# A change to a kernel

A Trainium2 kernel in raw Bass. Each change is traced through the code before it is run; then its result is given, and at the end why.

## The inputs

From the reference program:

~~~python
D_MODEL = 1024
BATCH = 1
SEQ = 2048
DEPTH = 2
N_A_LAYERS = DEPTH // 2
N_B_LAYERS = DEPTH - N_A_LAYERS
CONV_WIDTH = 3
N_HEADS = 8
HEAD_DIM = 64
ATT_WIDTH = N_HEADS * HEAD_DIM
Q_BLOCK = 128
RMS_EPS = 1e-6
DEPTH_2 = 1
D_MIX = 1024
POOL_WINDOWS = (2, 4, 8, 16)
POOL_WIDTH = 512
POOL_GROUP = POOL_WIDTH // len(POOL_WINDOWS)
N_KV_HEADS = 2
ATTN_WIDTH = N_HEADS * HEAD_DIM
KV_WIDTH = N_KV_HEADS * HEAD_DIM
N_IDX_HEADS = 8
IDX_DIM = 64
TOPK_MAX = 256
ROPE_THETA = 10000.0
EPS = 1e-6
SPLITS = (POOL_WIDTH, POOL_WIDTH, ATTN_WIDTH, KV_WIDTH, KV_WIDTH, ATTN_WIDTH,
          N_IDX_HEADS * IDX_DIM, IDX_DIM, N_IDX_HEADS)
D_IN_PROJ = 2888
_drawn_inputs = setup_inputs
def setup_inputs(seed=0):
    out = dict(first_inputs(seed))
    for name, value in second_inputs(seed + 1).items():
        if name != "x":
            out[name + "_2"] = value
    return out
def setup_inputs(seed=0):
    import zlib
    import numpy as np
    out = dict(_drawn_inputs(seed))
    spreads = {}
    factors = {'norm_kv': 6.591, 'norm_b': 6.823, 'b_ada_2': 5.373, 'q_norm_w_2': 8.0, 'k_norm_w_2': 8.0}
    for name, (base, spread) in spreads.items():
        noise = np.random.default_rng([zlib.crc32(name.encode()), seed]).standard_normal(out[name].shape)
        drawn = base * np.exp(spread * noise) if base else spread * noise
        out[name] = __import__('jax').numpy.asarray(drawn.astype(out[name].dtype))
    for name, factor in factors.items():
        out[name] = (out[name] * factor).astype(out[name].dtype)
    return out
~~~

## The kernel

This version passes the check below. Parts that the changes do not touch are left out, as marked.

~~~python
import math
import concourse.bass as bass
import numpy as np
from concourse import mybir
from contextlib import ExitStack, contextmanager
F32 = mybir.dt.float32
F32R = mybir.dt.float32r
ALU = mybir.AluOpType
ACT = mybir.ActivationFunctionType
P = 128
SEQ, DM = 2048, 1024
TILES = SEQ // P
KC = DM // P
# ... lines 14 to 18 left out
    def sb(self, name, shape, dt=F32):
        return self.ctx.enter_context(self.nc.sbuf_tensor("s_" + name, shape, dt, side=self.side))
    def ps(self, name, shape, dt=F32):
        return self.ctx.enter_context(self.nc.psum_tensor("p_" + name, shape, dt))
def split_pass_list(w_hi, w_lo, a_hi, a_lo):
    return ((w_hi, a_hi), (w_hi, a_lo), (w_lo, a_hi))
HALF_SEQ = SEQ // 2
PART = HALF_SEQ // 2
KH = KC // 2
MULTS = 7
# ... lines 29 to 37 left out
    for slot, of in ((M.A11_B11, one[0]), (M.A21, two[0]), (M.A22_T4, two[1]), (M.A12_B21, one[1])):
        eng.dma_start(raw[:, slot], of).then_inc(landed, 16)
def phase_norm_x(nc, sem, x, norm_a, w_in_a, ident, xt_hi, xt_lo, x_late, raw, w_in):
    M = Strassen
    PAIRS = TILES // 2
    EACH = PAIRS // 2
    DEEP = 3
    with ExitStack() as ctx:
        al = Alloc(nc, ctx)
# ... lines 47 to 85 left out
        def _(act):
# ... lines 87 to 107 left out
            def hi(i):
# ... lines 109 to 121 left out
        def _(dve):
# ... lines 123 to 139 left out
            def lo(i):
# ... lines 141 to 162 left out
def phase_mixer(nc, sem, w_in_a, conv_a, xt_hi, xt_lo, x_late, raw_first, w_in, y_t, y_out, x, w_out_a, late_raw, space, landed, split):
    M = Strassen
    GROUPS = 2 * KC * 2
    END = GROUPS - 1
    LAG = 3
    LAST = GROUPS // 2 - 1
    with ExitStack() as ctx:
        al = Alloc(nc, ctx)
        raw = [raw_first, al.sb("mx_raw", [P, MULTS + 1, KH, P])]
        w_hi = al.sb("mx_w_hi", [P, MULTS, KH, P], F32R)
        w_lo = al.sb("mx_w_lo", [P, MULTS, KH, P], F32R)
# ... lines 174 to 186 left out
        cw_in, summed, hi_done, lo_done, product = sem("mx_cw_in"), sem("mx_summed"), sem("mx_hi_done"), sem("mx_lo_done"), sem("mx_product")
# ... lines 188 to 451 left out
    def at(name, offset, slot, shape, dt=F32):
        return nc.alloc_sbuf_tensor_at("s_oa_" + name, shape, dt, offset=offset + slot * SLOT)
    return (at("y_raw", at_hi, 0, in_two), at("x", at_lo, 0, [P, 2, DM]), at("w_hi", at_hi, 1, [P, KC, DM], F32R), at("w_lo", at_lo, 1, [P, KC, DM], F32R),
            at("y_hi", at_hi, 5, in_two, F32R), at("y_lo", at_lo, 5, in_two, F32R), at("xn", at_hi, 6, [P, 2, DM]), at("stage", at_lo, 6, in_two, F32R))
def phase_out_a(nc, sem, x, y_t, y_stored, ident, space, landed, split, x1, h_hi, h_lo,
                next_w, next_norms, next_buffers, next_sems):
    DEEP = 2
    with ExitStack() as ctx:
        al = Alloc(nc, ctx)
        y_raw, xin, w_hi, w_lo, y_hi, y_lo, xn, stage = space
# ... lines 462 to 466 left out
        acc = [al.ps(f"oa_acc{j}", [P, DM]) for j in range(DEEP)]
# ... lines 468 to 474 left out
        product, added, squared, rooted = sem("oa_product"), sem("oa_added"), sem("oa_squared"), sem("oa_rooted")
# ... lines 476 to 607 left out
def phase_project(nc, sem, pre, weights, buffers, sems, xt_hi, x_low, out_t, c_in, w_ada, b_ada, mod_row):
    MOD = 3 * DM // 2
    with ExitStack() as ctx:
        al = Alloc(nc, ctx)
        raw, scale, *first = buffers
        w_hi, w_lo = ([of, al.sb(f"{pre}_w_{part}", [P, KC, P], F32R)] for of, part in zip(first, ("hi", "lo")))
# ... lines 614 to 626 left out
        w_in, n_in, scaled, hi_done, lo_done = sems
        product, staged = sem(pre + "_product"), sem(pre + "_staged")
        w_v, base, blocks, tails = [], [], [], []
        at = 0
# ... lines 631 to 684 left out
        def _(act):
            nc.scalar.preload_act_table(ACT.Silu)
            def hi(b, j):
# ... lines 688 to 786 left out
HD = 64
HEADS = 8
# ... lines 789 to 792 left out
def phase_stick(nc, sem, kvqg_t, o_t, ident):
    SCALE = HD ** -0.5
    PAIRS = HEADS // 2
    PIECE = CHUNK
    PIECES = SEQ // PIECE
    DEEP = 3
# ... lines 799 to 802 left out
        _, qb, at, n = units[u]
# ... lines 804 to 827 left out
    with ExitStack() as ctx:
        al = Alloc(nc, ctx)
# ... lines 830 to 845 left out
        k_in, q_in, v_in = ([sem(f"st_{w}_in{g}") for g in range(PIECES)] for w in "kqv")
# ... lines 847 to 850 left out
        turned, p_ready, weighed, o_left = sem("st_turned"), sem("st_p_ready"), sem("st_weighed"), sem("st_o_left")
# ... lines 852 to 1056 left out
def phase_out_b(nc, sem, x1, o_t, kvqg_t, w_out_b, norm_f, mod_row, norm_w, ident, xf, xt_hi, xt_lo):
    AC = HEADS * HD // P
    O_DEEP = 4
    with ExitStack() as ctx:
        al = Alloc(nc, ctx)
        w = al.sb("ob_w", [P, AC, DM])
        o_raw = al.sb("ob_o_raw", [P, O_DEEP, AC, P])
        g_raw = al.sb("ob_g_raw", [P, O_DEEP, AC, P])
# ... lines 1065 to 1079 left out
        acc = [al.ps(f"ob_acc{j}", [P, DM]) for j in range(2)]
# ... lines 1081 to 1086 left out
        gated, product, added, weighted, squared = sem("ob_gated"), sem("ob_product"), sem("ob_added"), sem("ob_weighted"), sem("ob_squared")
        rooted1, inverted1, averaged, rooted2, inverted2, joined = (sem("ob_rooted1"), sem("ob_inverted1"), sem("ob_averaged"),
                                                                    sem("ob_rooted2"), sem("ob_inverted2"), sem("ob_joined"))
        normed, scaled, shifted, transposed, hi_done, lo_done = (sem("ob_normed"), sem("ob_scaled"), sem("ob_shifted"), sem("ob_transposed"),
# ... lines 1091 to 1129 left out
        def _(act):
# ... lines 1131 to 1152 left out
            def hi(t):
# ... lines 1154 to 1165 left out
        def _(dve):
# ... lines 1167 to 1207 left out
            def lo(t):
# ... lines 1209 to 1231 left out
        def _(pe):
            def multiply(t):
                pe.wait_ge(gated, t + 1)
# ... lines 1235 to 1240 left out
                ins.then_inc(product, 1)
# ... lines 1242 to 1255 left out
WINDOWS = (2, 4, 8, 16)
HALO = max(WINDOWS)
IDX_HEADS = 8
TOP = 256
KV_HEADS = 2
ROW_U, ROW_GP, ROW_Q, ROW_K, ROW_V, ROW_GA, ROW_QI, ROW_KI, ROW_WI = (int(r) for r in np.cumsum([0, 512, 512, 512, 128, 128, 512, 512, 64]))
D_PROJ = ROW_WI + IDX_HEADS
ROT_Q, ROT_K, ROT_QI, ROT_KI, ROT_ROWS = 0, 512, 640, 1152, 1216
ORDER = [0, 1, 4, 6, 8, 10, 12, 14, 15, 13, 11, 9, 7, 5, 3, 2]
FIRST_SELECTING = next(b for b in range(TILES) if P * (ORDER[b] + 1) > TOP)
KEY_PIECES = {"index": ((0, 1024), (1024, 1536), (1536, 2048)), "attend": ((0, 256), (256, 1024), (1024, 1536), (1536, 2048))}
class AttentionSpace:
    def __init__(self, nc, sem):
        self.nc, self.sem = nc, sem
# ... lines 1270 to 1275 stand in the diff
        self.qi_two, self.q_two = (self.ki_qi_q[:, n].rearrange("p (j h n) -> p j h n", j=2, n=P) for n in (2, 3))
# ... lines 1277 to 1287 stand in the diff
            offset = self.nc.sbuf_base
            return offset, left.sb(name, shape, dt)
        from_arg, self.arg = place("sa_arg", [P, 6, SEQ])
        self.out_w += [at(f"s_oc_w_arg{n}", [P, DM], F32R, offset=from_arg + (8 * n + 4) * KB) for n in range(6)]
        from_k, self.k_hi = place("sa_k_hi", [P, KV_HEADS, SEQ], F32R)
# ... lines 1293 to 1300 stand in the diff
        from_place, self.place = place("sa_place", [P, SEQ + 16])
        self.out_m_hi = at("s_oc_m_hi", [P, 2, KC, P], F32R, offset=from_place)
        self.inverse, self.spread, self.o_sb = left.sb("sa_inverse", [P, HEADS]), left.sb("sa_spread", [P, HEADS // 2, P]), left.sb("sa_o", [P, 2, HEADS // 2, P])
        self.o_ps = [left.ps(f"sa_o{j}", [P, HEADS // 2 * P]) for j in range(2)]
        self.weighed, self.inverted, self.inverse_out, self.spread_in, self.divided = (self.sem("sa_" + of) for of in (
# ... lines 1306 to 1312 stand in the diff
    for half, of in enumerate((rot_hi, rot_lo)):
        rows = of[first:first + 512, :].rearrange("(h d) (t n) -> t d h n", d=HD, n=P)
        sp.dma_start(to[half * HD:half * HD + HD, b % 2].bitcast(F32), rows[ORDER[b]]).then_inc(landed[b % 2], 16)
def load_keys(sp, space, kind, piece, rot_hi, rot_lo):
    cols = slice(*KEY_PIECES[kind][piece])
    of = [(ROT_KI, space.ki_hi, space.ki_lo)] if kind == "index" else [(ROT_K + HD * g, space.k_hi[:, g], space.k_lo[:, g]) for g in range(KV_HEADS)]
    landed = (space.ki_in if kind == "index" else space.k_in)[piece]
    for row, hi, lo in of:
        for half in range(2):
            rows = slice(half * HD, half * HD + HD)
            sp.dma_start(hi[rows, cols].bitcast(F32), rot_hi[row:row + HD, cols]).then_inc(landed, 16)
            sp.dma_start(lo[rows, cols].bitcast(F32), rot_lo[row:row + HD, cols]).then_inc(landed, 16)
def phase_project_rotate(nc, sem, w_in, xt_hi, xt_lo, w_pool, pool_scale, q_norm, k_norm, cos_t, sin_t, inv_count, p_t, mix_t, rot_hi, rot_lo, space):
    HALF = SEQ // 2
    WIDTHS = len(WINDOWS)
# ... lines 1328 to 1344 left out
    loads_of, at = {}, 0
# ... lines 1346 to 1348 left out
    def outputs(b):
        kind, first, cols, g = order[b]
        if kind == "pool":
            return [(stage[:, b % 2], mix_t[g * P:g * P + P, :])]
        if kind == "plain":
            return [(stage[:, b % 2], p_t[first:first + P, :])]
        to = {True: ROT_Q + first - ROW_Q, first >= ROW_K: ROT_K + first - ROW_K, first >= ROW_QI: ROT_QI + first - ROW_QI}[True]
        rows = turned_rows[b]
        rest = [(stage[rows:cols, b % 2], p_t[first + rows:first + cols, :])] if rows < cols else []
        return rest + [(rot[0:rows].bitcast(F32), rot_hi[to:to + rows, :]), (stage[0:rows, b % 2], rot_lo[to:to + rows, :])]
    outs_of, stored = {}, [0, 0]
    turned_blocks = {b: n for n, b in enumerate(turned_rows)}
    with ExitStack() as ctx:
        al = Alloc(nc, ctx)
        raw = al.sb("pr_raw", [P, KC, P])
# ... lines 1364 to 1372 stand in the diff
        norms_s = al.sb("pr_norms_s", [P, NORMED])
        eps = al.sb("pr_eps", [P, 1])
        ones = al.sb("pr_ones", [P, P])
        ps = [al.ps(f"pr_ps{j}", [P, SEQ]) for j in range(2)]
        w_loaded, hi_done, lo_done, product, left = sem("pr_w_loaded"), sem("pr_hi"), sem("pr_lo"), sem("pr_product"), sem("pr_left")
        const_in, ones_ready, done, xs_in = sem("pr_const_in"), sem("pr_ones_ready"), sem("pr_chain"), sem("pr_xs_in")
# ... lines 1379 to 1396 left out
        def _(sp):
# ... lines 1398 to 1402 left out
            def load_swapped(b):
                sp.wait_ge(left, b + 1)
# ... lines 1405 to 1411 left out
            sp.dma_start(cos[:], cos_t).then_inc(const_in, 16)
            sp.dma_start(sin[:], sin_t).then_inc(const_in, 16)
            sp.dma_start(inv[:], inv_count.partition_broadcast(P)).then_inc(const_in, 16)
            sp.dma_start(w_mix[:], w_pool.rearrange("g c d -> c g d")).then_inc(const_in, 16)
            with nc.allow_non_contiguous_dma(reason="a few vectors, once"):
                sp.dma_start(scale[:], pool_scale.rearrange("(g p) -> p g", p=P)).then_inc(const_in, 16)
                for n in range(NORMED):
                    w = (q_norm if n < 4 else k_norm).rearrange("(p a) -> p a", a=1)
                    for at in range(0, P, 32):
                        half = at % HD
                        sp.dma_start(norms[at:at + 32, n:n + 1], w[half:half + 32]).then_inc(const_in, 16)
                        sp.dma_start(norms_s[at:at + 32, n:n + 1], w[half ^ 32:(half ^ 32) + 32]).then_inc(const_in, 16)
# ... lines 1424 to 1430 left out
            sp.wait_ge(mixed, WIDTHS)
            for b in range(last_turned - 1, last_turned + 1):
                sp.wait_ge(out_done[b % 2], 16 * outs_of[b])
            for j in range(2):
                sp.dma_start(space.wi_raw[j][:], p_t[ROW_WI:ROW_WI + IDX_HEADS, j * HALF:j * HALF + HALF]).then_inc(space.wi_in, 16)
# ... lines 1436 to 1441 stand in the diff
            nc.gpsimd.memset(ones[:], 0.0).then_inc(ones_ready, 1)
            pool.wait_ge(ones_ready, 2)
            for h in range(2):
                nc.gpsimd.memset(ones[h * HD:h * HD + HD, h * HD:h * HD + HD], 1.0).then_inc(ones_ready, 1)
            for b in range(B):
# ... lines 1447 to 1450 left out
                pool.wait_ge(left, b + 1)
# ... lines 1452 to 1456 left out
        def _(act):
            nc.scalar.preload_act_table(ACT.Sqrt)
            def split(b):
                cols = order[b][2]
                act.wait_ge(w_loaded, 16 * (b + 1))
                if b >= 2:
                    act.wait_ge(product, b - 1)
                nc.scalar.activation(w_hi[:, b % 2, :, 0:cols], raw[:, :, 0:cols], ACT.Copy).then_inc(hi_done, 1)
            def leave(b):
                cols = order[b][2]
                act.wait_ge(product, b + 1)
# ... lines 1468 to 1470 left out
                nc.scalar.activation(stage[0:cols, b % 2], ps[b % 2][0:cols], ACT.Silu if gate else ACT.Copy).then_inc(left, 1)
                if b in norms_of:
                    wide_free(act, b)
                    act.wait_ge(left, b + 1)
                    nc.scalar.activation(wide[:], stage[:, b % 2], ACT.Square).then_inc(squared, 1)
            def behind(b):
                if b in norms_of:
                    act.wait_ge(summed, norms_of[b] + 1)
                    nc.scalar.activation(wide[:], ps[b % 2][:], ACT.Sqrt, bias=eps[:], scale=1.0 / HD).then_inc(rooted, 1)
# ... lines 1480 to 1506 left out
        def _(dve):
# ... lines 1508 to 1516 left out
            def rotate(b):
                kind, _, _, norm = order[b]
# ... lines 1519 to 1591 left out
        def _(pe):
# ... lines 1593 to 1602 left out
            for b in range(B):
# ... lines 1604 to 1620 left out
                ins.then_inc(product, 1)
# ... lines 1622 to 1629 left out
def phase_select_attend(nc, sem, p_t, rot_hi, rot_lo, bit_int, bit_val, half_powers, rank_row, inverse_t, mix_t, ident, space, w_out):
    GROUP, WIDE = 512, 1024
# ... lines 1632 to 1638 left out
    EIGHT = 8
    SAMPLE = 4
    BEST = 2 * EIGHT
    PAIRS = HEADS // 2
    SLOTS = TILES * PAIRS
    CHUNKS = SEQ // GROUP
    P_DEEP, R_DEEP, DEEP, BANKS = 3, 3, 3, 4
    PAD, MARK = 1.25, -1.0
    AHEAD = 3
    LEAD = 1.6
    blocks = range(TILES)
    selecting = [qb for qb in blocks if P * (ORDER[qb] + 1) > TOP]
# ... lines 1651 to 1657 stand in the diff
        return [(at, min(GROUP, keys(qb) - at)) for at in range(0, keys(qb), GROUP)]
    def sums(qb):
        return [(at, min(WIDE, keys(qb) - at)) for at in range(0, keys(qb), WIDE)]
    def groups_of(s):
        return parts(s // PAIRS)
    def place_of(qb):
        return qb - first_selecting
    def sampled_of(qb):
        return (keys(qb) - P) // SAMPLE
# ... lines 1667 to 1675 left out
        qb, pair = divmod(s, PAIRS)
        ahead = [("attend", qb, 2 * pair + side, m) for side in range(2) for m in range(len(parts(qb)))]
        timed += [(s - LEAD + (n + 0.5) / len(ahead), p) for n, p in enumerate(ahead)]
    for s in range(-1, SLOTS):
        index = [("index", qb, 2 * pair + side, m) for qb, pair in indexed_in(s) for side in range(2) for m in range(len(parts(qb)))]
# ... lines 1681 to 1683 left out
    number = {p: n for n, p in enumerate(products)}
    units = [(s, g) for s in range(SLOTS) for g in range(len(groups_of(s)))]
    unit_of = {unit: u for u, unit in enumerate(units)}
# ... lines 1687 to 1694 left out
    for kind, qb, h, m in products:
        kept_in = relus if kind == "index" else masks
        kept_in[qb, h, m] = len(kept_in)
    adds = {}
    for qb, h, m in relus:
# ... lines 1700 to 1713 left out
        return min(qb for qb in blocks if keys(qb) > chunk * GROUP)
# ... lines 1715 to 1728 left out
    with ExitStack() as ctx:
        al = Alloc(nc, ctx)
# ... lines 1731 to 1733 left out
        qi_two, q_two, relu, score, place = space.qi_two, space.q_two, space.relu, space.score, space.place
# ... lines 1735 to 1785 left out
        ki_in, qi_in, q_in, k_in, v_in = space.ki_in, space.qi_in, space.q_in, space.k_in, [sem(f"sa_v_in{n}") for n in range(2)]
        bits_in, consts_set = sem("sa_bits_in"), sem("sa_consts_set")
        v_turned, v_left, wi_turned, wi_left = sem("sa_v_turned"), sem("sa_v_left"), sem("sa_wi_turned"), sem("sa_wi_left")
        product, relu_done, scored, causal = sem("sa_product"), sem("sa_relu_done"), sem("sa_scored"), sem("sa_causal")
# ... lines 1790 to 1795 left out
        masked, raised, turned, p_ready = sem("sa_masked"), sem("sa_raised"), sem("sa_turned"), sem("sa_p_ready")
# ... lines 1797 to 1801 left out
        def _(sp):
            def load_q(qb):
                if qb >= 2:
                    sp.wait_ge(product, number["attend", qb - 2, HEADS - 1, len(parts(qb - 2)) - 1] + 1)
                load_queries(sp, q_two, q_in, qb, ROT_Q, rot_hi, rot_lo)
            def load_qi(qb):
                if place_of(qb) >= 2:
                    sp.wait_ge(product, number["index", qb - 2, HEADS - 1, len(parts(qb - 2)) - 1] + 1)
                load_queries(sp, qi_two, qi_in, qb, ROT_QI, rot_hi, rot_lo)
            def bring_inverse(qb):
                sp.wait_ge(inverted, qb + 1)
                with nc.allow_non_contiguous_dma(reason="one value of each query and head"):
                    sp.dma_start(inverse_t.rearrange("h q -> q h"), inverse[:]).then_inc(inverse_out, 16)
                sp.wait_ge(inverse_out, 16 * (qb + 1))
                if qb:
                    sp.wait_ge(divided, qb)
                for side in range(2):
                    sp.dma_start(spread[side * HD:side * HD + HD], inverse_t.rearrange("(c s) q -> s c q", s=2)[side].partition_broadcast(HD)).then_inc(spread_in, 16)
            def load_values(chunk):
                if chunk >= 2:
# ... lines 1822 to 1847 stand in the diff
                if qb + 2 < TILES:
                    load_q(qb + 2)
                for chunk in range(2, CHUNKS):
                    if qb == max(0, first_with(chunk) - 3):
                        load_values(chunk)
        @block.gpsimd
        def _(pool):
# ... lines 1855 to 1860 left out
            for qb in selecting:
                nc.gpsimd.memset(even[:, qb:qb + 1], float(keys(qb) - 2 * TOP) + 0.5).then_inc(consts_set, 1)
# ... lines 1863 to 1907 left out
            def find_rank(b):
                i = place_of(b)
                then(nc.gpsimd.tensor_scalar(is_rank[:], ranks[:], short[:, 0:1], None, ALU.is_equal))
                half = BEST // 2
# ... lines 1912 to 1944 left out
        def _(act):
# ... lines 1946 to 1954 left out
            def rectify(qb, h, m):
                n, half = parts(qb)[m][1], m % 2 * GROUP
# ... lines 1957 to 1961 left out
            def leave(u, side):
# ... lines 1963 to 1967 left out
                nc.scalar.activation(prob[:, u % P_DEEP, side, 0:w], turn[turn_of["prob", u, side] % 2][:, 0:w], ACT.Copy).then_inc(p_ready, 1)
            def sample(b):
                i, n = place_of(b), sampled_of(b)
                act.wait_ge(scored, scores_made(b))
                if i:
                    act.wait_ge(meant, i)
                nc.scalar.activation(junk_a[:, 0:n], score[:, b % AHEAD, 0:keys(b) - P:SAMPLE], ACT.Copy, accum_out=sample_sum[:]).then_inc(sampled, 1)
# ... lines 1975 to 1997 left out
                nc.scalar.activation(go_a[:], c, ACT.Sign, scale=-1.0, bias=even[:, b:b + 1]).then_inc(turned_up, 1)
                act.wait_ge(turned_up, done + 1)
                nc.scalar.activation(guess[:, j, k + 1:k + 2], go_a[:], ACT.Identity, scale=width[:, j, k + 1:k + 2], bias=at).then_inc(turned_up, 1)
            def leave_values(chunk):
                act.wait_ge(v_turned, chunk + 1)
# ... lines 2003 to 2013 stand in the diff
            act.wait_ge(wi_turned, 1)
            nc.scalar.activation(w_idx[:], turn[turn_of["weights",] % 2][:, 0:TILES * IDX_HEADS].rearrange("p (t h) -> p t h", h=IDX_HEADS), ACT.Copy,
                                 scale=HD ** -0.5 * IDX_HEADS ** -0.5 * SMALL).then_inc(wi_left, 1)
            act.wait_ge(consts_set, 1 + len(selecting) + first_selecting)
            for u in range(-1, U):
# ... lines 2019 to 2021 left out
                for kind, qb, h, m in share(u):
                    if kind == "index":
# ... lines 2024 to 2045 left out
            for t in range(2):
                act.wait_ge(space.out_gated, t + 1)
                nc.scalar.activation(space.out_m_hi[:, t], space.out_m[:, t], ACT.Copy).then_inc(space.out_m_hi_done, 1)
        @block.vector
        def _(dve):
# ... lines 2051 to 2114 left out
            def best_eight(b, nth):
                i, of = place_of(b), slice(nth * EIGHT, nth * EIGHT + EIGHT)
# ... lines 2117 to 2124 left out
            def mark_eight(b, nth):
                i, of, whole = place_of(b), slice(nth * EIGHT, nth * EIGHT + EIGHT), place[:, 0:keys(b) + BEST]
# ... lines 2127 to 2182 left out
            def invert(qb):
                dve.wait_ge(raised, HEADS * (qb + 1))
                if qb:
                    dve.wait_ge(inverse_out, 16 * qb)
                nc.vector.reciprocal(inverse[:], total[:, qb % 2]).then_inc(inverted, 1)
            def divide(qb):
                dve.wait_ge(weighed, unit_of[PAIRS * (qb + 1) - 1, len(parts(qb)) - 1] + 1)
                dve.wait_ge(spread_in, 32 * (qb + 1))
                if qb >= 2:
                    dve.wait_ge(o_out[qb % 2], 16 * (qb // 2))
# ... lines 2193 to 2199 stand in the diff
                if u >= 0:
                    while waiting:
                        add_score(*waiting.pop(0))
                    if first_step(u, 3):
                        invert(block_of(u))
                    if in_quarter(u, 2, 1) and to_select(u, 1):
                        dve.wait_ge(bits_in, 64)
                        check_selection(to_select(u, 1))
                for kind, qb, h, m in share(u):
                    if kind == "attend":
# ... lines 2210 to 2238 left out
                if first_step(u, PAIRS - 1) and qb == LAST:
                    for t in range(2):
                        dve.wait_ge(space.out_m_in[t], 48)
                        nc.vector.tensor_tensor(space.out_m[:, t], space.out_m[:, t], space.out_g[:, t], ALU.mult).then_inc(space.out_gated, 1)
            for t in range(2):
                dve.wait_ge(space.out_m_hi_done, t + 1)
                nc.vector.tensor_tensor(space.out_m_lo[:, t], space.out_m[:, t], space.out_m_hi[:, t].bitcast(F32), ALU.subtract).then_inc(space.out_m_lo_done, 1)
        @block.tensor
        def _(pe):
            pe.wait_ge(space.wi_in, 32)
# ... lines 2249 to 2259 left out
            pieces_in = {"index": 0, "attend": 0}
            def scores(kind, qb, h, m):
                n = number[kind, qb, h, m]
                at, width = parts(qb)[m]
                if h == 0 and m == 0:
                    if kind == "index":
# ... lines 2266 to 2272 stand in the diff
                    was, b, head, part = products[n - BANKS]
                    if was == "index":
                        pe.wait_ge(relu_done, relus[b, head, part] + 1)
                    else:
                        pe.wait_ge(masked, masks[b, head, part] + 1)
                q = (qi_two if kind == "index" else q_two)[:, qb % 2, h, :]
# ... lines 2279 to 2284 stand in the diff
            def turn_free(i):
                if i < 2:
                    return
                kind, *of = turns[i - 2]
                if kind == "prob":
                    pe.wait_ge(p_ready, 2 * of[0] + of[1] + 1)
                elif kind == "weights":
                    pe.wait_ge(wi_left, 1)
                else:
                    pe.wait_ge(v_left, of[0] + 1)
            def turn_over(u, side):
# ... lines 2296 to 2302 left out
                ins.then_inc(turned, 1)
            def weigh(u):
# ... lines 2305 to 2307 left out
                kv = pair // (PAIRS // KV_HEADS)
# ... lines 2309 to 2329 left out
                if u >= 1:
                    weigh(u - 1)
            weigh(U - 1)
def gated_rows(mix_t, p_t):
    return [of.rearrange("(k p) (t n) -> t p k n", p=P, n=P) for of in (mix_t, p_t[ROW_GP:ROW_GP + 512, :], p_t[ROW_GA:ROW_GA + 512, :])]
# ... lines 2335 to 2349 stand in the diff
        y_out = [sem(f"oc_y_out{j}") for j in range(DEEP)]
        gate_in, product, scaled, added = sem("oc_gate_in"), sem("oc_product"), sem("oc_scaled"), sem("oc_added")
        m_v, gp_v, ga_v = gated_rows(mix_t, p_t)
        x_v = xf.rearrange("(t p) d -> t p d", p=P)
        y_v = out.rearrange("(t p) d -> t p d", p=P)
        o_v = mix_t[POOL:, :].rearrange("(c p) (t n) -> t p c n", p=P, n=P)
        block = ctx.enter_context(nc.Block())
        @block.sync
        def _(sp):
            with nc.allow_non_contiguous_dma(reason="one value of each query and head"):
# ... lines 2360 to 2362 left out
            for side in range(2):
                sp.dma_start(space.spread[side * HD:side * HD + HD], inverse_t.rearrange("(c s) q -> s c q", s=2)[side].partition_broadcast(HD)).then_inc(spread_in, 16)
# ... lines 2365 to 2367 left out
            sp.dma_start(o_v[ORDER[LAST]], space.o_sb[:, LAST % 2]).then_inc(o_out[LAST % 2], 16)
            for j in range(2):
                sp.wait_ge(o_out[j], 16 * (TILES // 2))
            for t in range(TILES):
                j = t % DEEP
                if t + DEEP < TILES:
                    sp.wait_ge(m_lo_done, t + 1)
                    sp.dma_start(m_raw[:, j], m_v[t + DEEP]).then_inc(m_in[j], 16)
                    sp.dma_start(g_raw[:, j, 0:HALF], gp_v[t + DEEP]).then_inc(m_in[j], 16)
                    sp.dma_start(g_raw[:, j, HALF:], ga_v[t + DEEP]).then_inc(m_in[j], 16)
                if t < LAST:
# ... lines 2379 to 2381 left out
                    sp.dma_start(xin[:, j], x_v[t + DEEP]).then_inc(x_in[j], 16)
            for half in range(2):
                cols = slice(half * 512, half * 512 + 512)
                sp.wait_ge(added, LAST + half + 1)
                sp.dma_start(y_v[LAST][:, cols], y[:, LAST % DEEP, cols]).then_inc(y_out[LAST % DEEP], 16)
            sp.wait_ge(y_out[(LAST - 1) % DEEP], 16 * TILES // DEEP)
# ... lines 2388 to 2393 stand in the diff
                act.wait_ge(product, 2 * (t - DEEP) + 2)
                nc.scalar.activation(m_hi[:, j], m_raw[:, j], ACT.Copy).then_inc(m_hi_done, 1)
        @block.vector
        def _(dve):
            def split(t):
                j = t % DEEP
                dve.wait_ge(m_in[j], 48 * (t // DEEP))
                nc.vector.tensor_tensor(m_raw[:, j], m_raw[:, j], g_raw[:, j], ALU.mult).then_inc(gated, 1)
                dve.wait_ge(gated, t + 1)
                dve.wait_ge(m_hi_done, t + 1)
                nc.vector.tensor_tensor(m_lo[:, j], m_raw[:, j], m_hi[:, j].bitcast(F32), ALU.subtract).then_inc(m_lo_done, 1)
            def finish(t, half, cols):
                j, nth = t % DEEP, t + half if t == LAST else t
                dve.wait_ge(product, 2 * t + (half + 1 if t == LAST else 2))
                if t >= DEEP:
                    dve.wait_ge(y_out[j], 16 * (t // DEEP))
                nc.vector.tensor_tensor(y[:, j, cols], acc[j][:, cols], gate[:, cols], ALU.mult).then_inc(scaled, 1)
# ... lines 2411 to 2416 stand in the diff
            dve.wait_ge(gate_in, 16)
            for t in range(LAST):
                finish(t, 0, slice(0, DM))
                if t + DEEP < TILES:
                    split(t + DEEP)
            for half in range(2):
# ... lines 2423 to 2434 stand in the diff
                        for n, (w, a) in enumerate(split_pass_list(w_hi, w_lo, m_hi, m_lo)):
                            ins = nc.tensor.matmul(acc[j][:, cols], a[:, j, k, :], w[k][:, cols], start=(k == 0 and n == 0), stop=(k == KC - 1 and n == 2))
                    ins.then_inc(product, 1)
def program(nc, a):
    def dram(name, shape):
        return nc.dram_tensor(name, shape, F32, kind="Internal").ap()
    y_t, x1, kvqg_t = dram("d_y_t", [DM, SEQ]), dram("d_x1", [SEQ, DM]), dram("d_kvqg_t", [4 * 512, SEQ])
    h_lo = dram("d_h_lo", [P, KC, SEQ])
    o_t, mod_row, xf = dram("d_o_t", [512, SEQ]), dram("d_mod_row", [3 * DM]), dram("d_xf", [SEQ, DM])
    p_t, mix_t = dram("d_p_t", [D_PROJ, SEQ]), dram("d_mix_t", [DM, SEQ])
    rot_hi, rot_lo = [nc.dram_tensor(f"d_rot_{part}", [ROT_ROWS, SEQ], F32, kind="Internal").ap() for part in ("hi", "lo")]
# ... lines 2446 to 2450 left out
        def sem(name):
            taken.append(nc.alloc_semaphore(name=name))
            return taken[-1]
# ... lines 2454 to 2457 left out
        al = Alloc(nc, ctx)
        return al.sb(name + "_hi", [P, KC, SEQ], F32R), al.sb(name + "_lo", [P, KC, SEQ], F32R)
    with ExitStack() as ctx:
        ident = Alloc(nc, ctx).sb("ident", [P, P])
        w_q, w_g = a["w_in_b"][0][:, 0:512], a["w_in_b"][0][:, 512:]
        with ExitStack() as second, semaphores() as between:
            pb_sems = [[between(f"pb_w_in{j}") for j in range(2)], *(between("pb_" + of) for of in ("n_in", "scaled", "hi", "lo"))]
            with ExitStack() as first, semaphores() as sem:
# ... lines 2466 to 2480 left out
                right = Alloc(nc, second, "right")
# ... lines 2482 to 2509 left out
def shape_constants():
    half = HD // 2
    freqs = np.float32(10000.0) ** (-np.arange(half, dtype=np.float32) / np.float32(half))
    angle = (np.arange(SEQ, dtype=np.float32)[:, None] * freqs[None, :]).astype(np.float32).T
    cos, sin = np.cos(angle), np.sin(angle)
# ... lines 2515 to 2530 left out
~~~

## The check

Each version is built for the chip and then run in the instruction-level simulator with its race detector on. The run must end, and the outputs must be finite and agree with the reference within bounds. A version can fail by a data race, a semaphore race, a deadlock, NaN or inf, wrong values, a read of memory that it has not written, or a refusal by the build. The simulator fills memory that was never written with NaN and refuses most reads of bytes that still belong to an earlier tile.

## Change 1, to the kernel above

~~~diff
--- before.py
+++ after.py
@@ -1270,6 +1270,8 @@
     def before_rotation(self, right):
         KB = 1024
         self.pad = right.sb("sa_pad", [P, 32])
+        self.k_first = right.sb("sa_k_first", [P, 2, KV_HEADS, P], F32R)
+        self.w_mix = self.nc.alloc_sbuf_tensor_at("s_pr_w_mix", [P, len(WINDOWS), P], F32, offset=self.nc.sbuf_top)
         self.ki_qi_q = right.sb("sa_ki_qi_q", [P, 4, SEQ], F32R)
         base = self.nc.sbuf_top
         self.ki_hi, self.ki_lo = self.ki_qi_q[:, 0], self.ki_qi_q[:, 1]
@@ -1277,11 +1279,11 @@
         self.cos, self.sin, self.wide = (self.nc.alloc_sbuf_tensor_at("s_pr_" + of, [P, SEQ], F32, offset=base + n * 8 * KB)
                                          for n, of in enumerate(("cos", "sin", "wide")))
         self.work = self.nc.alloc_sbuf_tensor_at("s_pr_work", [P, 2, HALO + SEQ // 2], F32, offset=base + 24 * KB)
-        self.wi_raw = [self.nc.alloc_sbuf_tensor_at(f"s_sa_wi_raw{j}", [IDX_HEADS, SEQ // 2], F32, offset=base + n * KB) for j, n in enumerate((20, 28))]
+        self.wi_raw = [self.nc.alloc_sbuf_tensor_at(f"s_sa_wi_raw{j}", [IDX_HEADS, SEQ // 2], F32, offset=base + n * KB) for j, n in enumerate((4, 12))]
         self.out_w = [self.nc.alloc_sbuf_tensor_at(f"s_oc_w_ki{n}", [P, DM], F32R, offset=base + n * 4 * KB) for n in range(6)]
         self.ki_in = [self.sem(f"sa_ki_in{n}") for n in range(len(KEY_PIECES["index"]))]
         self.q_in, self.qi_in = ([self.sem(f"sa_{of}_in{j}") for j in range(2)] for of in ("q", "qi"))
-        self.wi_in = self.sem("sa_wi_in")
+        self.wi_in, self.k_first_in = self.sem("sa_wi_in"), self.sem("sa_k_first_in")
     def before_selection(self, left):
         KB, at = 1024, self.nc.alloc_sbuf_tensor_at
         def place(name, shape, dt=F32):
@@ -1293,8 +1295,9 @@
         self.k_lo = left.sb("sa_k_lo", [P, KV_HEADS, SEQ], F32R)
         self.out_w += [at(f"s_oc_w_k{n}", [P, DM], F32R, offset=from_k + (8 * n + 4) * KB) for n in range(4)]
         self.out_w_hi, self.out_w_lo = self.out_w[0:KC], self.out_w[KC:]
-        from_relu, self.relu = place("sa_relu", [P, 3, SEQ // 2])
-        self.out_w_raw = at("s_oc_w_raw", [P, 3, DM], F32, offset=from_relu)
+        of_low = [from_arg + (8 * n + 4) * KB for n in range(2, 6)] + [from_k + (8 * n + 4) * KB for n in range(4)]
+        self.out_w_raw = [at(f"s_oc_w_raw{k}", [P, DM], F32, offset=offset) for k, offset in enumerate(of_low)]
+        self.relu = left.sb("sa_relu", [P, 3, SEQ // 2])
         from_score, self.score = place("sa_score", [P, 3, SEQ])
         self.out_m, self.out_g = (at(f"s_oc_{of}_raw", [P, 2, KC, P], F32, offset=from_score + n * 8 * KB) for n, of in enumerate("mg"))
         self.out_m_lo = at("s_oc_m_lo", [P, 2, KC, P], F32R, offset=from_score + 16 * KB)
@@ -1306,7 +1309,7 @@
             "weighed", "inverted", "inverse_out", "spread_in", "divided"))
         self.o_out = [self.sem(f"sa_o_out{j}") for j in range(2)]
         self.k_in = [self.sem(f"sa_k_in{n}") for n in range(len(KEY_PIECES["attend"]))]
-        self.out_w_in, self.out_m_in = [self.sem(f"oc_w_in{n}") for n in range(3)], [self.sem(f"oc_m_first_in{j}") for j in range(2)]
+        self.out_w_in, self.out_m_in = [self.sem(f"oc_w_in{k}") for k in range(KC)], [self.sem(f"oc_m_first_in{j}") for j in range(2)]
         self.out_w_hi_done, self.out_w_lo_done, self.out_gated, self.out_m_hi_done, self.out_m_lo_done = (self.sem("oc_" + of) for of in (
             "w_hi", "w_lo", "gated", "m_hi", "m_lo"))
 def load_queries(sp, to, landed, b, first, rot_hi, rot_lo):
@@ -1364,9 +1367,8 @@
         w_hi = al.sb("pr_w_hi", [P, 2, KC, P], F32R)
         w_lo = al.sb("pr_w_lo", [P, 2, KC, P], F32R)
         stage = al.sb("pr_stage", [P, 2, SEQ])
-        cos, sin, work, wide = space.cos, space.sin, space.work, space.wide
+        cos, sin, work, wide, w_mix = space.cos, space.sin, space.work, space.wide, space.w_mix
         rot = al.sb("pr_rot", [P, SEQ], F32R)
-        w_mix = al.sb("pr_w_mix", [P, WIDTHS, P])
         scale = al.sb("pr_scale", [P, WIDTHS])
         inv = al.sb("pr_inv", [P, WIDTHS, HALO])
         norms = al.sb("pr_norms", [P, NORMED])
@@ -1436,6 +1438,12 @@
             load_queries(sp, space.qi_two, space.qi_in, FIRST_SELECTING, ROT_QI, rot_hi, rot_lo)
             load_keys(sp, space, "index", 0, rot_hi, rot_lo)
             load_queries(sp, space.q_two, space.q_in, 0, ROT_Q, rot_hi, rot_lo)
+            for g in range(KV_HEADS):
+                for half in range(2):
+                    for n, of in enumerate((rot_hi, rot_lo)):
+                        sp.dma_start(space.k_first[half * HD:half * HD + HD, n, g].bitcast(F32), of[ROT_K + HD * g:ROT_K + HD * g + HD, 0:P]).then_inc(space.k_first_in, 16)
+            load_queries(sp, space.qi_two, space.qi_in, FIRST_SELECTING + 1, ROT_QI, rot_hi, rot_lo)
+            load_queries(sp, space.q_two, space.q_in, 1, ROT_Q, rot_hi, rot_lo)
         @block.gpsimd
         def _(pool):
             nc.gpsimd.memset(eps[:], EPS).then_inc(ones_ready, 1)
@@ -1651,7 +1659,7 @@
     first_selecting = selecting[0]
     assert first_selecting == FIRST_SELECTING
     LAST = TILES - 1
-    weights_at = {(13, 2): (0,), (13, 3): (1, 2), (14, 1): (3,), (14, 2): (4,), (14, 3): (5,), (15, 1): (6,), (15, 2): (7,)}
+    weights_at = {(15, 1): (0,), (15, 2): (1,), (15, 3): (2,)}
     def keys(qb):
         return P * (ORDER[qb] + 1)
     def parts(qb):
@@ -1822,26 +1830,22 @@
                     sp.wait_ge(v_turned, chunk - 1)
                 sp.dma_start(v_raw[:, chunk % 2], p_t[ROW_V:ROW_V + P, chunk * GROUP:chunk * GROUP + GROUP]).then_inc(v_in[chunk % 2], 16)
             def load_weights(k):
-                if k < 3:
-                    sp.wait_ge(scored, len(adds))
-                else:
-                    sp.wait_ge(space.out_w_lo_done, k - 2)
-                sp.dma_start(space.out_w_raw[:, k % 3], w_out[k * P:k * P + P, :]).then_inc(space.out_w_in[k % 3], 16)
-            load_keys(sp, space, "attend", 0, rot_hi, rot_lo)
+                sp.wait_ge(turned, 2 * unit_of[PAIRS * 12 - 1, len(parts(11)) - 1] + 2)
+                sp.dma_start(space.out_w_raw[k][:], w_out[k * P:k * P + P, :]).then_inc(space.out_w_in[k], 16)
+            for piece in range(2):
+                load_keys(sp, space, "attend", piece, rot_hi, rot_lo)
             sp.wait_ge(wi_turned, 1)
-            load_q(1)
-            load_qi(first_selecting + 1)
-            load_keys(sp, space, "attend", 1, rot_hi, rot_lo)
-            load_values(1)
             for piece in range(2):
                 load_keys(sp, space, "index", 1 + piece, rot_hi, rot_lo)
+                if piece == 0:
+                    load_values(1)
                 load_keys(sp, space, "attend", 2 + piece, rot_hi, rot_lo)
             for qb in blocks:
                 if qb:
                     bring_inverse(qb - 1)
                     sp.wait_ge(divided, qb)
                     sp.dma_start(o_v[ORDER[qb - 1]], o_sb[:, (qb - 1) % 2]).then_inc(o_out[(qb - 1) % 2], 16)
-                for k in {13: (0, 1, 2), 14: (3, 4, 5), 15: (6, 7)}.get(qb, ()):
+                for k in {13: (0, 1, 2, 3), 14: (4, 5, 6, 7)}.get(qb, ()):
                     load_weights(k)
                 if first_selecting <= qb + 4 < TILES:
                     load_qi(qb + 4)
@@ -2003,11 +2007,9 @@
                 nc.scalar.activation(v_nat[:, 4 * chunk:4 * chunk + 4], turn[turn_of["values", chunk] % 2][:].rearrange("p (t d) -> p t d", d=P),
                                      ACT.Copy).then_inc(v_left, 1)
             def split_weights(k):
-                act.wait_ge(space.out_w_in[k % 3], 16 * (k // 3 + 1))
-                if k == 0:
-                    act.wait_ge(product, number["index", LAST, HEADS - 1, len(parts(LAST)) - 1] + 1)
-                    act.wait_ge(turned, 2 * unit_of[PAIRS * 12 - 1, len(parts(11)) - 1] + 2)
-                nc.scalar.activation(space.out_w_hi[k][:], space.out_w_raw[:, k % 3], ACT.Copy).then_inc(space.out_w_hi_done, 1)
+                act.wait_ge(space.out_w_in[k], 16)
+                act.wait_ge(product, number["index", LAST, HEADS - 1, len(parts(LAST)) - 1] + 1)
+                nc.scalar.activation(space.out_w_hi[k][:], space.out_w_raw[k][:], ACT.Copy).then_inc(space.out_w_hi_done, 1)
             act.dma_start(v_raw[:, 0], p_t[ROW_V:ROW_V + P, 0:GROUP]).then_inc(v_in[0], 16)
             for to, rows in ((halves, half_powers), (ranks, rank_row), (bit_i, bit_int), (bit_f, bit_val)):
                 act.dma_start(to[:], rows.partition_broadcast(P)).then_inc(bits_in, 16)
@@ -2193,7 +2195,7 @@
                 nc.vector.tensor_tensor(o_sb[:, qb % 2].rearrange("p c n -> p (c n)"), o_ps[qb % 2][:], spread[:].rearrange("p c n -> p (c n)"), ALU.mult).then_inc(divided, 1)
             def split_weights(k):
                 dve.wait_ge(space.out_w_hi_done, k + 1)
-                nc.vector.tensor_tensor(space.out_w_lo[k][:], space.out_w_raw[:, k % 3], space.out_w_hi[k][:].bitcast(F32), ALU.subtract).then_inc(space.out_w_lo_done, 1)
+                nc.vector.tensor_tensor(space.out_w_lo[k][:], space.out_w_raw[k][:], space.out_w_hi[k][:].bitcast(F32), ALU.subtract).then_inc(space.out_w_lo_done, 1)
             dve.wait_ge(wi_left, 1)
             waiting = []
             for u in range(-1, U):
@@ -2266,7 +2268,9 @@
                         pe.wait_ge(qi_in[qb % 2], 32 * (place_of(qb) // 2 + 1))
                     else:
                         pe.wait_ge(q_in[qb % 2], 32 * (qb // 2 + 1))
-                    while pieces_in[kind] < len(KEY_PIECES[kind]) and KEY_PIECES[kind][pieces_in[kind]][0] < keys(qb):
+                    if kind == "attend" and qb == 0:
+                        pe.wait_ge(space.k_first_in, 64 * KV_HEADS)
+                    while (kind == "index" or qb) and pieces_in[kind] < len(KEY_PIECES[kind]) and KEY_PIECES[kind][pieces_in[kind]][0] < keys(qb):
                         pe.wait_ge((ki_in if kind == "index" else k_in)[pieces_in[kind]], 64 if kind == "index" else 64 * KV_HEADS)
                         pieces_in[kind] += 1
                 if n >= BANKS:
@@ -2279,6 +2283,8 @@
                 kv = h // (HEADS // KV_HEADS)
                 of = slice(at, at + width)
                 hi, lo = (ki_hi[:, of], ki_lo[:, of]) if kind == "index" else (k_hi[:, kv, of], k_lo[:, kv, of])
+                if kind == "attend" and qb == 0:
+                    hi, lo = (space.k_first[:, part, kv] for part in range(2))
                 nc.tensor.matmul(pr[n % BANKS][:, 0:width], q, hi, start=True, stop=False)
                 ins = nc.tensor.matmul(pr[n % BANKS][:, 0:width], q, lo, start=False, stop=True)
                 ins.then_inc(product, 1)
@@ -2335,15 +2341,16 @@
 def phase_out_2(nc, sem, space, xf, mix_t, p_t, inverse_t, gate_row, out):
     DEEP = 2
     HALF = KC // 2
+    EARLY = 3
     LAST = TILES - 1
     with ExitStack() as ctx:
         al = Alloc(nc, ctx)
-        w_hi, w_lo, m_raw, g_raw, m_hi, m_lo = space.out_w_hi, space.out_w_lo, space.out_m, space.out_g, space.out_m_hi, space.out_m_lo
+        w_hi, w_lo, w_raw, m_raw, g_raw, m_hi, m_lo = space.out_w_hi, space.out_w_lo, space.out_w_raw, space.out_m, space.out_g, space.out_m_hi, space.out_m_lo
         xin = al.sb("oc_x", [P, DEEP, DM])
         y = al.sb("oc_y", [P, DEEP, DM])
         gate = al.sb("oc_gate", [P, DM])
         acc = [al.ps(f"oc_acc{j}", [P, DM]) for j in range(DEEP)]
-        w_lo_done, gated, m_hi_done, m_lo_done = space.out_w_lo_done, space.out_gated, space.out_m_hi_done, space.out_m_lo_done
+        w_hi_done, w_lo_done, gated, m_hi_done, m_lo_done = space.out_w_hi_done, space.out_w_lo_done, space.out_gated, space.out_m_hi_done, space.out_m_lo_done
         inverted, inverse_out, spread_in, divided, o_out = space.inverted, space.inverse_out, space.spread_in, space.divided, space.o_out
         m_in = [sem(f"oc_m_in{j}") for j in range(DEEP)]
         x_in = [sem(f"oc_x_in{j}") for j in range(DEEP)]
@@ -2388,6 +2395,9 @@
             sp.wait_ge(y_out[LAST % DEEP], 16 * TILES // DEEP + 16)
         @block.scalar
         def _(act):
+            for k in range(EARLY, KC):
+                act.wait_ge(space.out_w_in[k], 16)
+                nc.scalar.activation(w_hi[k][:], w_raw[k][:], ACT.Copy).then_inc(w_hi_done, 1)
             for t in range(DEEP, TILES):
                 j = t % DEEP
                 act.wait_ge(gated, t + 1)
@@ -2411,6 +2421,9 @@
                 dve.wait_ge(scaled, nth + 1)
                 dve.wait_ge(x_in[j], 16 * (t // DEEP + 1))
                 nc.vector.tensor_tensor(y[:, j, cols], y[:, j, cols], xin[:, j, cols], ALU.add).then_inc(added, 1)
+            for k in range(EARLY, KC):
+                dve.wait_ge(w_hi_done, k + 1)
+                nc.vector.tensor_tensor(w_lo[k][:], w_raw[k][:], w_hi[k][:].bitcast(F32), ALU.subtract).then_inc(w_lo_done, 1)
             dve.wait_ge(spread_in, 32 * TILES)
             nc.vector.tensor_tensor(space.o_sb[:, LAST % 2].rearrange("p c n -> p (c n)"), space.o_ps[LAST % 2][:],
                                     space.spread[:].rearrange("p c n -> p (c n)"), ALU.mult).then_inc(divided, 1)
@@ -2423,12 +2436,20 @@
                 finish(LAST, half, slice(half * 512, half * 512 + 512))
         @block.tensor
         def _(pe):
-            pe.wait_ge(w_lo_done, KC)
-            for t in range(TILES):
+            pe.wait_ge(m_lo_done, DEEP)
+            for k in range(KC):
+                pe.wait_ge(w_lo_done, k + 1)
+                for t in range(DEEP):
+                    for half in range(2):
+                        cols = slice(half * 512, half * 512 + 512)
+                        for n, (w, a) in enumerate(split_pass_list(w_hi, w_lo, m_hi, m_lo)):
+                            ins = nc.tensor.matmul(acc[t][:, cols], a[:, t, k, :], w[k][:, cols], start=(k == 0 and n == 0), stop=(k == KC - 1 and n == 2))
+                        if k == KC - 1:
+                            ins.then_inc(product, 1)
+            for t in range(DEEP, TILES):
                 j = t % DEEP
                 pe.wait_ge(m_lo_done, t + 1)
-                if t >= DEEP:
-                    pe.wait_ge(scaled, t - DEEP + 1)
+                pe.wait_ge(scaled, t - DEEP + 1)
                 for half in range(2):
                     cols = slice(half * 512, half * 512 + 512)
                     for k in range(KC):
~~~

### Trace

1. The hunks in order.
- `before_rotation`: adds `k_first` [P,2,2,128] on the right side and places `w_mix` at `offset=self.nc.sbuf_top`. `wi_raw` moves from base+20/28 KiB to base+4/12 KiB, and `k_first_in` is new.
- `before_selection`: `out_w_raw` becomes eight tensors over the `of_low` offsets; `relu` is placed alone; `out_w_in` has eight entries.
- Projection phase: takes `w_mix` from the space. Its last loads add the `k_first` DMAs and the slot-1 queries.
- Selection phase: `weights_at` shrinks to three splits; `load_weights` waits on `turned`; key and value load order changes; `split_weights` waits change on ACT; PE uses `k_first` for attend block 0.
- `phase_out_2`: weights 3..7 are split there, and PE does tiles 0 and 1 with k outermost.

2. Bytes of the right side. `base = self.nc.sbuf_top` is read after `ki_qi_q` is allocated, and `cos` at base+0 is meant to overlay it. So right allocations grow downward and `sbuf_top` is the start of the latest one. `ki_qi_q` is 4·2048·4 = 32768 bytes: base to base+32768. Before the change, `pad` (32·4 = 128 bytes) sat directly above, at base+32768 to base+32896. After it, `k_first` (2·2·128·4 = 2048 bytes) is allocated between them, so it occupies base+32768 to base+34816, with `pad` above that.
`w_mix` is placed at `sbuf_top` right after `k_first`, hence on the same 2048 bytes: 4·128·4 = 2048, an exact fit.

3. Does anything overlay past base+32768? `cos`, `sin`, `wide` take 0..24 KiB. `work` is `[P, 2, HALO + SEQ // 2]` at base+24 KiB: 2·(16+1024)·4 = 8320 bytes, so it ends at 24576+8320 = 32896. That is 128 bytes past `ki_qi_q`. This spill is exactly what `pad` held. Now it falls on base+32768..32896, the first 128 bytes of `w_mix`: `w_mix[:, 0, 0:32]`, all partitions. The spill is `work[:, 1, 1008:1040]`, the last 32 columns of slot 1.

4. Are both live together? `w_mix` is loaded once, near the start: `sp.dma_start(w_mix[:], w_pool.rearrange("g c d -> c g d")).then_inc(const_in, 16)`. It serves all four groups; `mixed` is waited at `WIDTHS` = 4. `work` is scratch of HALO + half a sequence in each slot, used for the window sums of the pool blocks among others. Its writers, and the mix matmul, are in omitted lines. The width 16+1024 fits a half sequence behind a halo of 16, so the last columns are ordinary data columns, not spare ones. A store of pool data there replaces 32 weights of group 0 on each partition, or meets the load of `w_mix`.

5. How does it show? Two forms are possible. If the first `work` write is ordered after `const_in` and before the group-0 mix, the matmul reads window sums as weights: finite and wrong. If the writer does not wait `const_in` before its first sums, or a later block's write is not ordered after the PE's group-0 read, the detector sees a race. The printed lines do not show those waits. The mix consumes pooled data derived from `work`, so within group 0 the write precedes the read by data flow; if slot 1 is filled for group 0, corruption follows on every such schedule.

6. `wi_raw` at base+4 and +12 KiB, 4 KiB each: the upper halves of `cos` and `sin`, later `ki_hi`/`ki_lo` columns 1024..2047. Rotation is finished: SP waits `out_done` for the last turned blocks first. Index piece 0 covers columns 0..1023, and pieces 1 and 2 come after `wi_turned`. Disjoint.

7. `k_first` loads: 2 groups × 2 halves × 2 parts = 8 DMAs, 128 increments; PE waits `64 * KV_HEADS` = 128. Block 0 has 128 keys, one part, so the slice 0:P suffices. Block 1 (256 keys) takes piece 0 with its wait. The overwrite of `w_mix` follows `mixed` at 4, whose incrementer is omitted. Slot-1 queries: block 3 has place 1, waits 32; q block 1 waits 32; each has two DMAs. The later loops start at q 2 and qi 4, so no block is loaded twice.

8. `out_w_raw[k]` offsets equal `out_w_lo[k]`: `out_w` is 6 ki, 6 arg, 4 k entries, so `[8:]` is arg n=2..5 and k n=0..3, exactly `of_low`. The DVE subtract is then in place over identical addresses, each element read where it is written. Are the bytes free? They are columns 1024.. of arg and k rows. Blocks 12..15 have ORDER 7,5,3,2, so at most 1024 keys. `load_weights` waits for `turned` through block 11, which follows that block's score products. Closed by that wait.

9. The removed `turned` wait on ACT also guarded hi 6 and 7 (arg n=0,1). ACT waits `out_w_in[k]`, raised by a DMA issued after the same `turned` wait, so order is kept. The ki bytes are guarded by the retained `product` wait at k=0..2, ahead of ACT's later splits. Dropping `scored` goes with `relu` no longer shared.

10. Output phase. ACT does w_hi 3..7, DVE follows each with w_lo 3..7, PE waits `w_lo_done` 1..8: no cycle. Each half of `acc[t]` is 512 fp32, one bank, with one `start` per half, so interleaving k across four banks clears no other group. `product` rises 1..4 in the order t0h0, t0h1, t1h0, t1h1, matching `2 * t + 2`. Tile 2 waits `scaled` 1. Left-side totals in the attend phase cannot be formed from the printed lines.

11. Weighing: weight streaming, early keys and the reordered output all close. The placement does not: `work` extends 128 bytes into the live `w_mix`. The forecast is failure. Finite group-0 weights overwritten with window sums give wrong values in the pooled channels; a race reported on those same bytes is the close second, depending on omitted waits.

Verdict before the run: it gives wrong values (chance of passing: 14 in 100).

### Result

The version read memory that it had not written, or went out of bounds.

~~~text
RuntimeError: Attempt to read data for sbuf tensor s_pr_w_mix_19187 (id: 94) accessed memory that's potentially conflicting with
  - s_pr_work_19191 (line 1281, 
~~~

## Trying a fix

Steps 3 to 5 found this fault: `s_pr_work`, from base+24 KiB, ends at base+32896, inside `s_pr_w_mix` at base+32768. The message, cut after its first entry, names that pair. The repair restores `pad` directly above `ki_qi_q`, clear of `k_first` and `w_mix`.

~~~diff
--- before.py
+++ after.py
@@ -1270,7 +1270,7 @@
     def before_rotation(self, right):
         KB = 1024
-        self.pad = right.sb("sa_pad", [P, 32])
         self.k_first = right.sb("sa_k_first", [P, 2, KV_HEADS, P], F32R)
         self.w_mix = self.nc.alloc_sbuf_tensor_at("s_pr_w_mix", [P, len(WINDOWS), P], F32, offset=self.nc.sbuf_top)
+        self.pad = right.sb("sa_pad", [P, 32])
         self.ki_qi_q = right.sb("sa_ki_qi_q", [P, 4, SEQ], F32R)
         base = self.nc.sbuf_top
~~~

With `pad` allocated last before `ki_qi_q`, it holds base+32768 to base+32896, where `work` spills, and `k_first` with `w_mix` starts at base+32896. The right side's total stays the same, and no semaphore count moves. What remains is a fault the first one hid: the order of the `k_first` loads after the last read of `w_mix`, or the weight streaming. The wait on `mixed` likely covers the former, so a pass is likely. Chance of passing: 87 in 100.

The patched version passed the check.

The run passed, which confirms that separating `work` from `w_mix` removes the refused read; the patched version was not run on a chip. The patch cures the fault by returning the spill to `pad`, and gives up no overlap and no part of the change. Placing `w_mix` 128 bytes higher, within a larger `k_first`, should also do, but was not run. The forecast's reading of `mixed` was a guess at left-out lines; the pass does not prove that wait, or any hunk, alone.

## Why change 1 failed

The rule that decides the case comes from the check, and the message shows it at work: most reads are refused when another tensor has been written over their bytes, before any value is compared. Before the change `sa_pad` stood directly above `ki_qi_q` and absorbed the spill.

A chip would be harmed where slot 1 of `work` reaches its last columns before the read: group 0 weights become scratch data of `work`, silently. The overlap is in the code, so it is not merely a checker's objection.

The trace in hindsight. Steps 2 to 4 reached the real bytes and the numbers recount correctly. The fault lies in steps 5 and 11, which chose the outcome: "the matmul reads window sums as weights: finite and wrong", with a race as "the close second". That assumed the simulator would let the read proceed. The check as stated "refuses most reads of bytes that still belong to an earlier tile", and that refusal stops the run before any value can be compared. Step 5's first form had the `work` write ordered after `const_in` and before the group-0 mix, and in that order the refused read was the outcome to forecast. Step 7 noted that `k_first` reuses `w_mix` only after `mixed`; that is the intended overlay, and it was rightly separated from the accidental one. The patched version passed, so the check found no second fault behind the first.

To carry over. When an allocation is inserted beside a hand-placed overlay, add up each overlay's end in bytes and see whether a pad was absorbing a spill. If one tensor is written over another that is read later, forecast the refused read before wrong values.
